# A change to a kernel

A Trainium2 kernel in raw Bass. Each change is traced through the code before it is run; then its result is given, and at the end why.

## The inputs

From the reference program:

~~~python
D_MODEL = 1024
BATCH = 1
SEQ = 256
DEPTH = 1
N_META = 16
CONV_WIDTH = 3
D_CONV = D_MODEL
CONV_GROUPS = 16
SB_HEAD_DIM = 64
SB_HEADS = 16
D_ATTN = SB_HEADS * SB_HEAD_DIM
N_BRANCH = 2
D_IN = 3 * D_CONV + 3 * D_ATTN + N_BRANCH * D_MODEL
D_FF = 2816
Q_BLOCK = 128
RMS_EPS = 1e-6
DEPTH_2 = 2
SSD_WIDTH = D_MODEL
SSD_HEAD_DIM = 64
SSD_HEADS = SSD_WIDTH // SSD_HEAD_DIM
SSD_GROUPS = 2
SSD_HEADS_PER_GROUP = SSD_HEADS // SSD_GROUPS
SSD_STATE = 64
SSD_CONV = 4
SSD_CHUNK = 128
SSD_CONV_DIM = SSD_WIDTH + 2 * SSD_GROUPS * SSD_STATE
GLA_HEADS = 8
GLA_VALUE_WIDTH = D_MODEL
GLA_KEY_WIDTH = D_MODEL // 2
GLA_HEAD_K = GLA_KEY_WIDTH // GLA_HEADS
GLA_HEAD_V = GLA_VALUE_WIDTH // GLA_HEADS
GLA_GATE_RANK = 16
GLA_GATE_NORMALIZER = 16.0
GLA_CHUNK = 64
EVEN_SPLITS = (SSD_WIDTH, SSD_CONV_DIM, SSD_HEADS, GLA_KEY_WIDTH, GLA_KEY_WIDTH, GLA_VALUE_WIDTH, GLA_GATE_RANK, GLA_VALUE_WIDTH)
EVEN_IN_WIDTH = sum(EVEN_SPLITS)
MOBA_HEADS = 16
MOBA_HEAD_DIM = 64
def setup_inputs(seed=0):
    out = dict(first_inputs(seed))
    for name, value in second_inputs(seed + 1).items():
        if name != "x":
            out[name + "_2"] = value
    return out
def setup_inputs(seed=0):
    import zlib
    import numpy as np
    out = dict(_drawn_inputs(seed))
    spreads = {}
    factors = {'b_gate': 7.532,
     'even_norm_2': 3.858,
     'even_conv_b_2': 6.131,
     'even_ssd_norm_2': 7.505,
     'even_gate_b_2': 5.795,
     'even_gla_norm_2': 8.0,
     'odd_norm_2': 8.0,
     'final_norm_2': 20.306,
     'even_d_skip_2': 22.345}
    for name, (base, spread) in spreads.items():
        noise = np.random.default_rng([zlib.crc32(name.encode()), seed]).standard_normal(out[name].shape)
        drawn = base * np.exp(spread * noise) if base else spread * noise
        out[name] = jnp.asarray(drawn.astype(out[name].dtype))
    for name, factor in factors.items():
        out[name] = (out[name] * factor).astype(out[name].dtype)
    return out
~~~

## The kernel

This version passes the check below. Parts that the changes do not touch are left out, as marked.

~~~python
from contextlib import ExitStack
import numpy as np
import concourse.bass as bass
from concourse import mybir
F32 = mybir.dt.float32
F32R = mybir.dt.float32r
I32 = mybir.dt.int32
ALU = mybir.AluOpType
ACT = mybir.ActivationFunctionType
AX_X = mybir.AxisListType.X
P = 128
D = 1024
KT = D // P
META = 16
L = 256
T = META + L
TA = META - 2
TC = TA - 2
NA = T - TA
# ... lines 20 to 23 left out
E_Z, E_XS, E_B, E_C, E_DT, E_Q, E_K, E_V, E_LR, E_G = 0, 1024, 2048, 2176, 2304, 2320, 2832, 3344, 4368, 4384
# ... lines 25 to 29 left out
def tiles_of_stream():
    out = []
    def w(stage, i, name, col, k=KT, k0=0):
        out.append((stage, i, [(name, kt, col) for kt in range(k0, k0 + k)], 1))
    def x(stage, i, name, col, n, wide):
        out.append((stage, i, [(name, kt, col + c * P) for kt in range(KT) for c in range(wide)], n))
    for i in range(KT):
        w("k", i, "w_in", 4096 + i * P)
    for i in range(2):
        x("v", i, "w_in", 5120 + i * 512, 3, 4)
    for i in range(KT):
        w("q", i, "w_in", 3072 + i * P)
        w("c", i, "w_in", 1024 + i * P)
        w("h", i, "w_in", 2048 + i * P)
        w("b", i, "w_in", i * P)
    for i in range(0, KT, 2):
        for j in (i, i + 1):
            w("gc", j, "w_in", 6144 + j * P)
            w("ga", j, "w_in", 7168 + j * P)
            w("pc", j, "w_proj_conv", j * P)
        for j in (i, i + 1):
            w("pa", j, "w_proj_attn", j * P)
    for i in range(KT):
        w("wo", i, "w_out", i * P)
    for i in range(FT):
        w("fu", i, "w_up_gate", i * P)
        w("fg", i, "w_up_gate", FF + i * P)
    for i in range(KT):
        w("fd", i, "w_down", i * P, FT)
# ... lines 59 to 73 stand in the diff
        w("eo1", i, "even_w_out_2", i * P)
    for i in range(KT):
        w("eo2", i, "even_w_out_2", i * P, k0=KT)
    for i in range(KT):
        w("mk", i, "odd_w_in_2", 1024 + i * P)
    for i in range(2):
        x("mv", i, "odd_w_in_2", 2048 + i * 512, 2, 4)
    for i in range(KT + MZ_LAG):
        if i < KT:
            w("mq", i, "odd_w_in_2", i * P)
        if i >= MZ_LAG:
            w("mz", i - MZ_LAG, "odd_w_in_2", 3072 + (i - MZ_LAG) * P)
    for i in range(KT):
        w("mo", i, "odd_w_out_2", i * P)
    return out
BPC = 8
CW = BPC * P
STREAM = tiles_of_stream()
FIRST_BLOCK, FIRST_OUT = {}, {}
_b = _o = 0
for _s, _i, _blocks, _n in STREAM:
    FIRST_BLOCK[_s, _i], FIRST_OUT[_s, _i] = _b, _o
    _b += len(_blocks)
# ... lines 97 to 100 left out
BLOCKS_OF = {(s, i): len(b) for s, i, b, n in STREAM}
OUTS_OF = {(s, i): n for s, i, b, n in STREAM}
# ... lines 103 to 114 left out
for _s, _i, _blocks, _n in STREAM:
# ... lines 116 to 120 left out
def build(nc, xT, params, weights, masks, gate_w2, out, scratch):
    with ExitStack() as ctx:
# ... lines 123 to 125 left out
        def S(name):
            if name not in sems:
                sems[name] = ctx.enter_context(nc.semaphore(name))
            return sems[name]
# ... lines 130 to 144 left out
        arena = sb("arena", ARENA)
# ... lines 146 to 150 left out
        xhi, xlo, H = v3(xhi_t[:], KT), v3(xlo_t[:], KT), v3(h_t[:], KT)
# ... lines 152 to 207 left out
        zs = A5(2, L)
        gs = A5(4, L)
# ... lines 210 to 228 left out
        eg = A10(2, L)
# ... lines 230 to 257 left out
            def sig(self, ins, name, k=1):
                ins.then_inc(S(name), k)
                self.n[name] = self.n.get(name, 0) + k
                self.last = (name, self.n[name])
                return ins
            def step(self, ins):
                return self.sig(ins, self.own)
            def settle(self):
                if self.last:
                    self.eng.wait_ge(S(self.last[0]), self.last[1])
# ... lines 268 to 272 left out
        for s_, i_, b_, n_ in STREAM:
            f = FIRST_BLOCK[s_, i_]
            for j in range(len(b_)):
                if (f + j) % BPC == BPC - 1:
                    if j == len(b_) - 1:
                        freed[(f + j) // BPC] = ("out_ready", FIRST_OUT[s_, i_] + n_)
                    elif n_ > 1:
                        parts += 1
                        freed[(f + j) // BPC] = ("chunk_read", parts)
                    else:
                        parts += 1
                        freed[(f + j) // BPC] = ("chunk_read", parts)
        def chunk_of(tile):
            f = FIRST_BLOCK[tile]
            return [c for c in range(f // BPC, (f + BLOCKS_OF[tile]) // BPC + 1)
                    if f <= c * BPC + BPC - 1 < f + BLOCKS_OF[tile]]
        taken = {}
        cnt = {}
        for s_, i_, b_, n_ in STREAM:
            name = {"gc": "gate_raw", "ga": "gate_raw", "pc": "conv_merged", "pa": "att_merged", "wo": "mout_ready",
                    "fd": "mout_ready", "fu": "u_ready", "fg": "ffn_y", "es": "small_ready", "ez": "z_half",
                    "eg": "z_half", "ev": "v_taken", "eb": "conv_in",
                    "ec": "conv_in", "ex": "conv_in", "eo1": "eo1_taken", "eo2": "h_ready", "mo": "h_ready", "mz": "mz_half"}.get(s_, "out_taken")
            for o in range(n_):
                if name == "h_ready" and s_ == "eo2" and i_ == 0:
# ... lines 298 to 304 stand in the diff
        @block.sync
        def _(sp_):
            half = KT // 2 * T
            for c in range(NCHUNKS):
                if c < 2:
                    sp_.dma_start(h_t[:, c * half:(c + 1) * half], xT[:, c * half:(c + 1) * half]).then_inc(
                        S(f"load_x{c}"), 16)
                if c >= RAW:
                    sp_.wait_ge(S("lo_ready"), c - RAW + 1)
                s = c % RAW
                sp_.dma_start(raw[:, s * CW:(s + 1) * CW], weights[c]).then_inc(S(f"raw{s}"), 16)
            for i in OUT_ORDER[0::2]:
                sp_.wait_ge(S("final"), OUT_ORDER.index(i) + 1)
                sp_.dma_start(out[:, i, :], mout[:, i, 0:L]).then_inc(S("stored"), 16)
            sp_.wait_ge(S("stored"), 16 * KT)
        @block.gpsimd
        def _(pool):
            g = Steps(pool, "pool_step")
            g.sig(nc.gpsimd.memset(keysT[:, :, T:3 * P], 0.0), "zeroed")
            g.sig(nc.gpsimd.memset(vals[:, 2, :], 0.0), "zeroed")
            def add_normed(first, t0):
                for kt in range(1, KT):
                    pool.wait_ge(S("normed"), first + kt + 1)
# ... lines 328 to 364 left out
            def gla_products(p):
# ... lines 366 to 373 left out
                for e in range(2):
                    rows = slice(64 * e, 64 * e + 64)
                    g.settle()
                    g.step(nc.gpsimd.tensor_tensor(qg[rows, k, e, :], eg[rows, k, :], e_q[rows, k, :], ALU.mult))
# ... lines 378 to 408 left out
        def _(act):
# ... lines 410 to 427 left out
            def feed(tile):
                for _ in chunk_of(tile):
                    split_hi()
# ... lines 431 to 440 left out
            def inverse_rms(dst, width, total, nth, src=None, cols=None):
                act.wait_ge(S("sums_ready"), nth)
                src = bank(SSB)[:, 0:width] if src is None else src
                a.step(A(dst, src, ACT.Ln, scale=1.0 / total, bias=epsb))
                a.settle()
                a.sig(A(dst, dst, ACT.Exp, scale=-0.5), "rms_ready")
# ... lines 447 to 495 left out
            for i in range(0, KT, 2):
                for j in (i, i + 1):
                    for k, s_ in enumerate(("gc", "ga")):
                        if (s_, j) != ("gc", 0):
                            feed((s_, j))
# ... lines 501 to 542 left out
            def tap(tile, ct, dst):
                n = CONVS.index(tile)
                act.wait_ge(S("conv_in"), n + 1)
                a.sig(A(dst, scr2[:, n % 2, 0:L], ACT.Identity, scale=pcol("even_conv", ct),
                        bias=pcol("even_conv_b", ct)), "conv_tap")
            def gate_logs(n):
# ... lines 549 to 551 left out
                for k in range(2):
                    b_ = bank(4)[:, L * k:L * k + L]
                    a.step(A(gtmp[:, k, :], b_, ACT.Abs, bias=pcol("gate_b", 2 * n + k), scale=-1.0))
                for k in range(2):
                    b_ = bank(4)[:, L * k:L * k + L]
                    a.step(A(grel[:, k, :], b_, ACT.Relu, bias=pcol("gate_b", 2 * n + k), scale=-1.0))
# ... lines 558 to 561 left out
            def half_tanh(tile, src):
                if tile in CONVS:
                    act.wait_ge(S("xconv"), CONVS.index(tile) + 1)
                else:
                    act.wait_ge(S("z_half"), taken[FIRST_OUT[tile]][1])
                a.sig(A(th[:, HALF[tile] % 2, :], src, ACT.Tanh), "z_tanh")
            def spread(u):
                act.dma_start(bc, scratch[2 * u:2 * u + 2, :].rearrange("(o h) t -> o h t", o=1)
                              .partition_broadcast(P)).then_inc(S("spread"), 16)
            feed(("es", 0))
            feed(("eb", 0))
            act.wait_ge(S("small_ready"), 1)
            a.step(A(small1[0:16, :], sm[0:16, :], ACT.Abs, bias=pcol("dt_bias")[0:16]))
            a.step(A(small2[0:16, :], sm[0:16, :], ACT.Relu, bias=pcol("dt_bias")[0:16]))
            a.step(A(acol[0:16, 0:1], pcol("a_log")[0:16], ACT.Exp))
            act.wait_ge(S("act_step"), a.n["act_step"] - 2)
            a.step(A(small1[0:16, :], small1[0:16, :], ACT.Exp, scale=-1.0))
            a.settle()
            a.sig(A(small1[0:16, :], small1[0:16, :], ACT.Ln, bias=one[0:16]), "dt_ln")
            feed(("ec", 0))
            tap(("eb", 0), 8, bT)
            gate_logs(0)
            act.wait_ge(S("acs_ready"), 1)
            act.dma_start(scratch, acs[0:16, :]).then_inc(S("bc_out"), 16)
# ... lines 586 to 599 stand in the diff
            a.step(A(rcol[:, 1:2], bank(6)[:, P:P + 1], ACT.Copy))
            a.sig(A(tkc, bank(6)[:, 256:512].rearrange("p (a b) -> p a b", a=2), ACT.Copy), "tkc_ready")
            a.settle()
            half_tanh(("ex", 1), xs[:, 1, :])
            def decays(u):
                act.wait_ge(S("spread"), 16 * (u + 1))
                need(act, "y_ready", u - 1)
                for h in (2 * u, 2 * u + 1):
                    for t in range(2):
                        w_ = slice(0, L) if t == 0 else slice(L, CC)
                        a.step(A(dec[:, h % 4, w_], bc[:, h % 2, P * t:L], ACT.Relu,
                                 bias=tkc[:, t, LR_ROW + h:LR_ROW + h + 1], scale=-1.0))
                done = a.n["act_step"]
                for n, h in enumerate((2 * u, 2 * u + 1)):
                    act.wait_ge(S("act_step"), done - 2 + 2 * n)
                    a.sig(A(dec[:, h % 4, :], dec[:, h % 4, :], ACT.Exp, scale=-1.0), "decay_exp")
                if u + 1 < KT:
                    spread(u + 1)
            def take_values(p):
                need(act, "gla_o", p - 1)
                for o in range(2):
                    n = FIRST_OUT["ev", p] + o
                    act.wait_ge(S("out_ready"), n + 1)
                    a.sig(A(vb[:, p % 2, o, :], bank(BANK_OF[n])[:, 0:L], ACT.Copy, scale=rcol[:, o:o + 1]), "v_taken")
            def take_keys(p):
                act.wait_ge(S("klT_ready"), p + 1)
                need(act, "kv_ready", p - 1)
                a.sig(A(klt[:, p % 2].rearrange("p a b -> p (a b)"), bank(6)[:, 0:L], ACT.Copy), "klt_ready")
            def ssd_high(u):
# ... lines 629 to 632 left out
            def gla_exps(p):
# ... lines 634 to 641 left out
                a.sig(A(eg[:, k, :], gcs[:, p, :], ACT.Exp, scale=-1.0 / 16), "gla_exp")
# ... lines 643 to 645 left out
            def gla_rms(p):
                exp_and_ln()
                act.wait_ge(S("gla_sums"), p + 1)
                need(act, "gla_og", 2 * p)
                a.settle()
                a.step(A(orv, bank(4), ACT.Ln, scale=1.0 / P, bias=epsb))
                a.settle()
                a.sig(A(orv, orv, ACT.Exp, scale=-0.5), "gla_rms")
            def gla_high(p):
                for h in (2 * p, 2 * p + 1):
                    act.wait_ge(S("gla_og"), h + 1)
                    a.sig(A(ehi[:, KT + h, :], gs[:, h % 4, :], ACT.Copy), "go_hi")
            feed(("ev", 0))
            decays(0)
            for p in range(4):
                u = 2 * p
                if p:
                    feed(("eq", p))
                    feed(("ek", p))
                    gla_squares(p - 1)
                gla_exps(p)
                if p:
                    feed(("ev", p))
# ... lines 669 to 679 stand in the diff
                ssd_high(u)
                if p < 3:
                    feed(("ex", u + 2))
                    tap(("ex", u + 2), u + 2, xs[:, u + 2, :])
                    half_tanh(("ex", u + 2), xs[:, u + 2, :])
                if p == 0:
                    gate_logs(1)
                feed(("ez", u + 1))
                half_tanh(("ez", u + 1), zs[:, 1, :])
                if p < 3:
                    decays(u + 2)
                feed(("eg", u + 1))
                half_tanh(("eg", u + 1), gs[:, (u + 1) % 4, :])
                ssd_high(u + 1)
                if p < 3:
                    feed(("ex", u + 3))
                    tap(("ex", u + 3), u + 3, xs[:, u + 3, :])
                    half_tanh(("ex", u + 3), xs[:, u + 3, :])
            gla_squares(3)
            exp_and_ln()
            feed(("eo1", 0))
            inverse_rms(rpost[:, 0:L], L, D, 6)
            gla_rms(3)
# ... lines 703 to 715 left out
            def soft_exp(j):
                for h in (2 * j, 2 * j + 1):
                    act.wait_ge(S("m_max"), h + 1)
                    q, s_ = h % 4, mst[:, h % 4, :]
                    a.step(A(pr[:, q, 0:P], pr[:, q, 0:P], ACT.Exp, scale=-1.0, bias=s_[:, 0:1],
                             accum_out=s_[:, 2:3]))
                    a.sig(A(pr[:, q, P:CC], pr[:, q, P:CC], ACT.Exp, scale=-1.0, bias=s_[:, 1:2],
                            accum_out=s_[:, 3:4]), "m_exp")
# ... lines 724 to 760 left out
        def _(dve):
            d = Steps(dve, "dve_step")
            V = nc.vector
            nxt = [0]
            TT, STT, TS = V.tensor_tensor, V.scalar_tensor_tensor, V.tensor_scalar
# ... lines 766 to 774 left out
            def feed(tile):
                for _ in chunk_of(tile):
                    split_lo()
            def result(tile, o=0, width=NA):
                n = FIRST_OUT[tile] + o
                dve.wait_ge(S("out_ready"), n + 1)
                return bank(BANK_OF[n])[:, 0:width]
            def x_low_of(kt, gain, t0, base):
                dve.wait_ge(S("x_hi"), base + kt + 1)
                d.sig(STT(out=xlo[:, kt, t0:T], in0=H[:, kt, t0:T], scalar=pcol(gain, kt),
# ... lines 785 to 795 left out
            for i in range(KT):
                r = result(("k", i), 0, T)
# ... lines 798 to 805 left out
            for i in range(2):
# ... lines 807 to 809 left out
                for o in range(3):
                    n = P if o < 2 else T - L
                    r = result(("v", i), o, 512)
# ... lines 813 to 815 left out
            def fail(h):
# ... lines 817 to 819 left out
                d.step(STT(out=fz[:, h % 2, :], in0=bank(4 + h % 2)[:, 0:ZC], scalar=0.0, in1=sp[:, h % 2, :],
# ... lines 821 to 823 left out
            def log_weight(h):
                dve.wait_ge(S("loga_ready"), h + 1)
                d.settle()
                d.sig(STT(out=fz[:, h % 2, :], in0=bank(4 + h % 2)[:, 0:ZC], scalar=0.0, in1=mask("stick_neg"),
# ... lines 828 to 836 left out
            for p in range(KT):
                r = result(("q", p), 0, NA)
                need(dve, "z_ready", p - 1)
                d.sig(STT(out=qpair[:, p % 2, TA:T], in0=r, scalar=0.125, in1=rinv[:, TA:T],
# ... lines 841 to 845 left out
                r = result(("c", p), 0, T - TC)
# ... lines 847 to 849 left out
                r = result(("h", p), 0, T - TC)
# ... lines 851 to 859 left out
                for j in (1, 2):
                    d.settle()
                    d.step(STT(out=c_, in0=ch[:, TC + j:T - 2 + j], scalar=pcol("conv_mix", KT * j + p), in1=c_,
# ... lines 863 to 866 left out
                r = result(("b", p), 0, NA)
# ... lines 868 to 876 left out
            def gate_raw(s, i, j):
                r = result((s, i), 0, NA)
# ... lines 879 to 881 left out
            def conv_branch(i):
                r = result(("pc", i), 0, NA)
# ... lines 884 to 890 left out
            for i in range(0, KT, 2):
# ... lines 892 to 898 left out
                for j in (i, i + 1):
                    r = result(("pa", j), 0, NA)
# ... lines 901 to 911 left out
            def out_tiles(stage, t0, base):
                for i in range(KT):
                    for _ in chunk_of((stage, i))[:-1]:
                        split_lo()
                    r = result((stage, i), 0, T - t0)
# ... lines 917 to 921 left out
            def post_norm(nth, gain_post, gain_pre, base, t0):
                dve.wait_ge(S("rms_ready"), nth)
                d.settle()
                def low(kt):
                    dve.wait_ge(S("x_hi"), base + kt + 1)
                    d.sig(STT(out=xlo[:, kt, t0:T], in0=H[:, kt, t0:T], scalar=pcol(gain_pre, kt),
                              in1=xhi[:, kt, t0:T].bitcast(F32), op0=ALU.mult, op1=ALU.subtract), "x_split")
                for kt in range(KT):
                    m = mout[:, kt, t0:T]
                    d.sig(STT(out=m, in0=m, scalar=pcol(gain_post, kt), in1=rpost[:, t0:T], op0=ALU.mult, op1=ALU.mult),
# ... lines 932 to 943 left out
            for i in range(FT):
                u, c_ = fu[:, i % 2, :], fcv[:, i % 2, :]
                r = result(("fu", i), 0, NA)
# ... lines 947 to 951 left out
                for j in (1, 2):
                    d.settle()
                    ins = STT(out=c_, in0=u[:, j:L + j], scalar=pcol("conv_ffn", FT * j + i), in1=c_,
                              op0=ALU.mult, op1=ALU.add)
                    d.sig(ins, "u_conv") if j == 2 else d.step(ins)
                r = result(("fg", i), 0, L)
# ... lines 958 to 968 left out
            dve.wait_ge(S("rms_ready"), 5)
            rL = rinv[:, META:T]
            r = result(("es", 0), 0, L)
            d.sig(TT(sm, r, rL, ALU.mult), "small_ready")
            feed(("es", 0))
            def conv_in(tile):
                r = result(tile, 0, L)
                d.settle()
                d.sig(TT(scr2[:, CONVS.index(tile) % 2, 3:3 + L], r, rL, ALU.mult), "conv_in")
            def conv_rest(tile, ct, dst):
                n = CONVS.index(tile)
                dve.wait_ge(S("conv_tap"), n + 1)
                for j in (1, 2, 3):
                    d.settle()
                    ins = STT(out=dst, in0=scr2[:, n % 2, j:L + j], scalar=pcol("even_conv", 10 * j + ct), in1=dst,
                              op0=ALU.mult, op1=ALU.add)
                    d.sig(ins, "xconv") if j == 3 else d.step(ins)
            def convolve(tile, ct, dst):
                conv_in(tile)
                feed(tile)
                conv_rest(tile, ct, dst)
            def z_full(tile, dst, src=None, name="dve_step", rows=slice(0, P)):
                src = dst if src is None else src
# ... lines 992 to 997 stand in the diff
                    d.sig(V.tensor_tensor_scan(gcs[:, 2 * n + k, :], mask("restart"), gtmp[:, k, :], 0.0, ALU.mult,
                                               ALU.add), "decay_sum")
            conv_in(("eb", 0))
            feed(("eb", 0))
            conv_in(("ec", 0))
            dve.wait_ge(S("dt_ln"), 1)
            d.step(TT(scans[0:16, :], small2[0:16, :], small1[0:16, :], ALU.add))
            d.step(TS(acol[0:16, 1:2], acol[0:16, 0:1], -1.0, None, ALU.mult))
            d.settle()
            d.step(TS(small2[0:16, :], scans[0:16, :], acol[0:16, 1:2], None, ALU.mult))
            d.settle()
            d.sig(V.tensor_tensor_scan(acs[0:16, :], mask("ones")[0:16, 0:L], small2[0:16, :], 0.0, ALU.mult, ALU.add),
                  "acs_ready")
            d.settle()
            d.sig(V.tensor_copy(scans[LR_ROW:LR_ROW + 16, :], acs[0:16, :]), "scans_ready")
            feed(("ec", 0))
# ... lines 1014 to 1027 stand in the diff
                need(dve, "gla_qk", p - 1)
                d.sig(STT(out=e_q[:, p % 2, :], in0=r, scalar=0.125, in1=rL, op0=ALU.mult, op1=ALU.mult), "out_taken")
            def take_keys(p):
                r = result(("ek", p), 0, L)
                d.sig(TT(e_k[:, p % 2, :], r, rL, ALU.mult), "out_taken")
            take_queries(0)
# ... lines 1034 to 1049 stand in the diff
                dtv = tkc[:, :, 2 * u:2 * u + 2].unsqueeze(3).to_broadcast([P, 2, 2, 64])
                d.sig(TT(xd.rearrange("p t (h c) -> p t h c", c=64),
                         bank(5)[:, 0:L].rearrange("p (t h c) -> p t h c", t=2, c=64), dtv, ALU.mult), "xd_ready")
            def ssd_y(u):
                dve.wait_ge(S("y_ready"), u + 1)
                d.sig(STT(out=xs[:, u, :], in0=xs[:, u, :], scalar=pcol("d_skip", u), in1=bank(5)[:, 0:L],
                          op0=ALU.mult, op1=ALU.add), "ssd_y")
            def gate_y(u):
                d.settle()
                d.sig(TT(xs[:, u, :], xs[:, u, :], zs[:, u % 2, :], ALU.mult), "yz_ready")
            def ssd_low(u):
                dve.wait_ge(S("ye_hi"), u + 1)
                d.sig(STT(out=elo[:, u, :], in0=xs[:, u, :], scalar=pcol("ssd_norm", u),
                          in1=ehi[:, u, :].bitcast(F32), op0=ALU.mult, op1=ALU.subtract), "ye_split")
            def gla_scores(p):
                dve.wait_ge(S("sc_ready"), p + 1)
                for t in range(2):
                    ins = V.copy_predicated(sc[:, t, :], mask("chunk").bitcast(I32), bank(6)[:, L * t:L * t + L])
                    d.sig(ins, "sc_taken") if t else d.step(ins)
            def gla_states(p):
                dve.wait_ge(S("kv_ready"), p + 1)
                kv = [bank((6, 4)[n % 2])[:, P * n:P * n + P] for n in range(3)]
                d.step(V.tensor_copy(st[:, 0, :], kv[0]))
                for n in (1, 2):
                    d.settle()
                    ins = STT(out=st[:, n, :], in0=st[:, n - 1, :], scalar=eg[:, p % 2, 64 * n + 63:64 * n + 64],
                              in1=kv[n], op0=ALU.mult, op1=ALU.add)
                    d.sig(ins, "st_ready") if n == 2 else d.step(ins)
            def gla_norm(p):
                dve.wait_ge(S("gla_rms"), p + 1)
                for hh in range(2):
                    w_ = slice(L * hh, L * hh + L)
                    ins = STT(out=orv[:, w_], in0=bank(6)[:, w_], scalar=pcol("gla_norm"), in1=orv[:, w_],
                              op0=ALU.mult, op1=ALU.mult)
                    d.sig(ins, "gla_on") if hh else d.step(ins)
                d.settle()
                for hh in range(2):
                    g_ = gs[:, (2 * p + hh) % 4, :]
                    d.sig(TT(g_, g_, orv[:, L * hh:L * hh + L], ALU.mult), "gla_og")
            def gla_low(p):
                for h in (2 * p, 2 * p + 1):
                    dve.wait_ge(S("go_hi"), h + 1)
                    d.sig(TT(elo[:, KT + h, :], gs[:, h % 4, :], ehi[:, KT + h, :].bitcast(F32), ALU.subtract),
                          "go_split")
            dve.wait_ge(S("tkc_ready"), 1)
            for p in range(4):
                u = 2 * p
                if p:
                    take_queries(p)
                    gla_states(p - 1)
                    feed(("eq", p))
                    z_full(("ex", u + 1), xs[:, u + 1, :], name="xsilu")
                    ssd_args(u)
                    take_keys(p)
                    feed(("ek", p))
                else:
                    ssd_args(0)
# ... lines 1107 to 1130 stand in the diff
                    conv_rest(("ex", u + 2), u + 2, xs[:, u + 2, :])
                z_half(("ez", u + 1), zs[:, 1, :])
                feed(("ez", u + 1))
                ssd_low(u)
                if p < 3:
                    z_full(("ex", u + 2), xs[:, u + 2, :], name="xsilu")
                z_half(("eg", u + 1), gs[:, (u + 1) % 4, :])
                ssd_y(u + 1)
                if p:
                    gla_scores(p)
                feed(("eg", u + 1))
                z_full(("ez", u + 1), zs[:, 1, :])
                gate_y(u + 1)
                z_full(("eg", u + 1), gs[:, (u + 1) % 4, :])
                ssd_low(u + 1)
                if p == 0:
                    decay_sums(1)
                    gla_scores(0)
                if p < 3:
                    convolve(("ex", u + 3), u + 3, xs[:, u + 3, :])
            gla_states(3)
            def residual(stage, then):
                for i in range(KT):
                    r = result((stage, i), 0, L)
# ... lines 1155 to 1162 left out
            for i in range(KT):
                r = result(("eo1", i), 0, L)
                t_ = zs[:, i % 2, :]
# ... lines 1166 to 1177 left out
            for i in range(KT):
                r = result(("mk", i), 0, L)
                d.sig(TT(mkT[:, i, :], r, rL, ALU.mult), "out_taken")
# ... lines 1181 to 1185 left out
            for i in range(2):
# ... lines 1187 to 1189 left out
                for o in range(2):
                    r = result(("mv", i), o, 512)
                    d.sig(TS(mval[:, o, 512 * i:512 * i + 512], r, rcol[:, o:o + 1], None, ALU.mult), "out_taken")
                split_lo()
            def scores_max(j):
                dve.wait_ge(S("s_ready"), j + 1)
                for h in (2 * j, 2 * j + 1):
                    s_, t_ = pr[:, h % 4, :], mst[:, h % 4, :]
                    b_ = bank(4 + 2 * (j % 2) + h % 2)
                    for t in range(2):
                        w_ = slice(0, P) if t == 0 else slice(P, CC)
                        ins = V.tensor_tensor_reduce(out=s_[:, w_], in0=b_[:, w_], in1=mask("causal_neg")[:, w_],
# ... lines 1202 to 1204 left out
            def normalise(j):
# ... lines 1206 to 1210 left out
                for h in (2 * j, 2 * j + 1):
                    s_, t_ = pr[:, h % 4, :], mst[:, h % 4, :]
                    for t in range(2):
                        w_ = slice(0, P) if t == 0 else slice(P, CC)
                        ins = TS(s_[:, w_], s_[:, w_], t_[:, 6 + t:7 + t], None, ALU.mult)
# ... lines 1216 to 1223 left out
            for i in range(KT + 1):
                if i >= 1:
                    scores_max(i - 1)
                if i < KT:
                    r = result(("mq", i), 0, L)
                    need(dve, "s_ready", i - 1)
                    d.sig(STT(out=mqp[:, i % 2, :], in0=r, scalar=0.125, in1=rL, op0=ALU.mult, op1=ALU.mult),
# ... lines 1231 to 1236 left out
                if i >= MZ_LAG:
                    j = i - MZ_LAG
                    r = result(("mz", j), 0, L)
                    d.settle()
                    d.sig(STT(out=mz[:, j % 2, :], in0=r, scalar=0.5, in1=rL, op0=ALU.mult, op1=ALU.mult), "mz_half")
# ... lines 1242 to 1244 left out
                if i >= MZ_LAG:
                    dve.wait_ge(S("mz_tanh"), j + 1)
                    d.step(STT(out=mzs[:, j % 4, :], in0=mzs[:, j % 4, :], scalar=1.0, in1=mz[:, j % 2, :],
# ... lines 1248 to 1254 left out
            d.sig(STT(out=mout[:, KT - 1, 0:L], in0=H[:, KT - 1, META:T], scalar=pcol("final_norm", KT - 1), in1=rL,
                      op0=ALU.mult, op1=ALU.mult), "final")
            for i in range(KT - 1):
                d.sig(TT(mout[:, i, 0:L], mout[:, i, 0:L], rL, ALU.mult), "final")
        @block.tensor
        def _(pe):
# ... lines 1261 to 1267 left out
            def project(tile, hi, lo, a, b, ready=None, toks=None):
                f, nb, no = FIRST_BLOCK[tile], BLOCKS_OF[tile], FIRST_OUT[tile]
                for o in range(OUTS_OF[tile]):
                    bank_free(no + o)
                step = 1 if toks is None else nb // KT
                for j in range(0, nb, step):
                    c, kt = (f + j) // BPC, j // step
                    at = (c % RING) * CW + ((f + j) % BPC) * P
                    if (f + j) % BPC == 0 or j == 0:
                        pe.wait_ge(S("lo_ready"), c + 1)
                    if ready is not None:
                        ready(kt)
                    first, last = j == 0, j + step >= nb
                    outs = [None] if toks is None else toks
                    for o, tok in enumerate(outs):
                        for n, (w_, x_) in enumerate(((whi, hi), (whi, lo), (wlo, hi))):
                            wt = w_[:, at:at + step * P]
                            s0, s1 = first and n == 0, last and n == 2
                            if tok is None:
                                ins = mm(bank(BANK_OF[no])[:, 0:b - a], wt, x_[:, kt, a:b], start=s0, stop=s1)
                            else:
                                t0, t1 = tok
                                ins = mm(bank(BANK_OF[no + o])[0:t1 - t0, 0:step * P], x_[:, kt, t0:t1], wt,
                                         start=s0, stop=s1)
                        if last:
                            ins.then_inc(S("out_ready"), 1)
                    if (f + j + step) % BPC == 0 and not last:
                        ins.then_inc(S("chunk_read"), 1)
            def project_together(tiles, hi, lo, spans, ready, after=None):
                for tile in tiles:
                    bank_free(FIRST_OUT[tile])
                for kt in range(KT):
                    ready(kt)
                    for tile, (a, b) in zip(tiles, spans):
# ... lines 1302 to 1307 left out
                        for n, (w_, x_) in enumerate(((whi, hi), (whi, lo), (wlo, hi))):
# ... lines 1309 to 1321 left out
            def rinv_by_token(starts, nth):
                pe.wait_ge(S("rms_ready"), nth)
                for n, (t0, t1) in enumerate(starts):
# ... lines 1325 to 1327 left out
            toksL = [(META, META + P), (META + P, T)]
# ... lines 1329 to 1334 left out
            for i in range(2):
                project(("v", i), xhi, xlo, 0, T, toks=toks3)
            def scores(p):
                pe.wait_ge(S("out_taken"), Q_TAKEN[p])
                need(pe, "loga_taken", 2 * p)
                for n, (c0, k0, t0) in enumerate(SEG):
# ... lines 1341 to 1357 left out
            def attend(p):
                pe.wait_ge(S("a_ready"), 2 * p + 2)
                need(pe, "att_split", p - 1)
                for n, (c0, k0, t0) in enumerate(SEG):
# ... lines 1362 to 1406 left out
                    S("sums_ready"), 1)
            for i in range(KT):
                project(("wo", i), yhi[:, MERGED], ylo[:, MERGED], 0, NA,
                        (lambda kt: pe.wait_ge(S("merged_split"), kt + 1)) if i == 0 else None)
            out_sums(1, KT, TA)
            project_together([("fu", 0), ("fg", 0), ("fu", 1)], xhi, xlo, [(TA, T), (META, T), (TA, T)], x_ready(KT))
            sums(2 * KT, TA, T, 3)
            project(("fg", 1), xhi, xlo, META, T)
            for i in range(2, FT):
                project(("fu", i), xhi, xlo, TA, T)
                project(("fg", i), xhi, xlo, META, T)
            for i in range(KT):
                project(("fd", i), fhi, flo, 0, L,
                        (lambda kt: pe.wait_ge(S("ffn_split"), kt + 1)) if i == 0 else None)
            out_sums(2, 3 * KT, META)
            project_together([("es", 0), ("eb", 0), ("ec", 0)], xhi, xlo, [(META, T)] * 3, x_ready(2 * KT))
            sums(4 * KT, META, T, 5)
            def low_ranks(n):
                for k in range(2):
                    i = 2 * n + k
                    ins = mm(bank(4)[:, L * k:L * k + L], gw2[:, P * i:P * i + P], sm, start=True, stop=True)
                ins.then_inc(S("lowrank"), 1)
            project(("ex", 0), xhi, xlo, META, T)
# ... lines 1430 to 1435 stand in the diff
            pe.wait_ge(S("scans_ready"), 1)
            for t in range(2):
# ... lines 1438 to 1444 stand in the diff
                for t in range(2):
# ... lines 1446 to 1451 stand in the diff
                for t in range(2):
                    ins = tr(bank(5)[:, P * t:P * t + P], xs[:, u, P * t:P * t + P], ident)
                ins.then_inc(S("xT_ready"), 1)
            def ssd_heads(u):
                pe.wait_ge(S("xd_ready"), u + 1)
                for h in (2 * u, 2 * u + 1):
                    pe.wait_ge(S("m_ready"), h + 1)
                    rows = slice(64 * (h % 2), 64 * (h % 2) + 64)
                    for t in range(2):
                        ins = mm(bank(5)[rows, P * t:L], xd[:, t, rows], dec[:, h % 4, (0, L)[t]:(L, CC)[t]],
                                 start=t == 0, stop=t == 1, skip_group_check=True)
                ins.then_inc(S("y_ready"), 1)
            def ssd_sums():
                pe.wait_ge(S("sum_part"), KT - 1)
                mm(bank(SSB)[:, 0:L], ones, sqacc, start=True, stop=True).then_inc(S("sums_ready"), 1)
            def turn_keys(p):
                pe.wait_ge(S("gla_kl"), p + 1)
                need(pe, "gla_on", p)
                for t in range(2):
                    ins = tr(bank(6)[:, P * t:P * t + P], kb[:, p % 2, P * t:P * t + P], ident)
                ins.then_inc(S("klT_ready"), 1)
            def gla_scores(p):
                pe.wait_ge(S("gla_qk"), p + 1)
# ... lines 1475 to 1492 left out
            def gla_out(p):
                pe.wait_ge(S("st_ready"), p + 1)
                ob = bank(6).rearrange("p (e t) -> p e t", e=2)
                for t in range(2):
                    for e in range(2):
                        mm(ob[:, e, P * t:P * t + P], vb[:, p % 2, t, P * e:P * e + P], sc[:, t, P * e:P * e + P],
                           start=t == 0 and e == 0, stop=False, skip_group_check=True)
                for n in (1, 2, 3):
                    ins = mm(ob[:, :, 64 * n:64 * n + 64], st[:, n - 1, :], qg[:, p % 2, :, 64 * n:64 * n + 64],
                             start=False, stop=n == 3, skip_group_check=True)
                ins.then_inc(S("gla_o"), 1)
            def gla_sums(p):
                pe.wait_ge(S("gla_sq"), p + 1)
                mm(bank(4), ones, osq, start=True, stop=True).then_inc(S("gla_sums"), 1)
            pe.wait_ge(S("tkc_ready"), 1)
            for p in range(4):
                u = 2 * p
                if p:
                    project(("eq", p), xhi, xlo, META, T)
                    turn_x(u)
                    gla_kv(p - 1)
                    project(("ek", p), xhi, xlo, META, T)
                    gla_out(p - 1)
# ... lines 1516 to 1536 stand in the diff
                gla_scores(p)
                if p < 3:
                    project(("ex", u + 3), xhi, xlo, META, T)
            gla_kv(3)
            def ssd_out(i):
                project(("eo1", i), ehi, elo, 0, L,
                        (lambda kt: pe.wait_ge(S("ye_split"), kt + 1)) if i == 0 else None)
            ssd_out(0)
            ssd_sums()
            gla_out(3)
            ssd_out(1)
            gla_sums(3)
            for i in range(2, KT):
                ssd_out(i)
            for i in range(KT):
                project(("eo2", i), ehi[:, KT:], elo[:, KT:], 0, L,
                        (lambda kt: pe.wait_ge(S("go_split"), kt + 1)) if i == 0 else None)
            project(("mk", 0), xhi, xlo, META, T, x_ready(3 * KT))
            out_sums(3, 5 * KT, META)
            for i in range(1, KT):
                project(("mk", i), xhi, xlo, META, T)
            rinv_by_token(toksL, 7).then_inc(S("rinv_T"), 1)
            for i in range(2):
                project(("mv", i), xhi, xlo, META, T, toks=toksL)
# ... lines 1561 to 1578 left out
            def m_attend(j):
                pe.wait_ge(S("p_taken"), 2 * j + 2)
                b_ = bank(4 + 2 * (j % 2))
                for t, (c0, c1) in enumerate(((0, L), (L, CC))):
                    for e in range(2):
                        h, rows = 2 * j + e, slice(64 * e, 64 * e + 64)
                        ins = mm(b_[rows, P * t:L], mval[:, t, 64 * h:64 * h + 64], prT[:, e, c0:c1],
# ... lines 1586 to 1640 left out
def kernel(**inputs):
# ... lines 1642 to 1644 left out
    mats = {k: f[k][0] for k in ("w_in", "w_proj_conv", "w_proj_attn", "w_out", "w_up_gate", "w_down", "even_w_in_2",
                                 "even_w_out_2", "odd_w_in_2", "odd_w_out_2")}
    small = np.zeros((D, P), np.float32)
    small[:, 0:16] = mats["even_w_in_2"][:, E_DT:E_DT + 16]
    small[:, LR_ROW:LR_ROW + 16] = mats["even_w_in_2"][:, E_LR:E_LR + 16]
# ... lines 1650 to 1652 left out
    for _, _, blocks, _ in STREAM:
# ... lines 1654 to 1683 left out
~~~

## The check

Each version is built for the chip and then run in the instruction-level simulator with its race detector on. The run must end, and the outputs must be finite and agree with the reference within bounds. A version can fail by a data race, a semaphore race, a deadlock, NaN or inf, wrong values, a read of memory that it has not written, or a refusal by the build. The simulator fills memory that was never written with NaN and refuses most reads of bytes that still belong to an earlier tile.

## Change 1, to the kernel above

~~~diff
--- before.py
+++ after.py
@@ -59,15 +59,18 @@
     w("es", 0, "small", 0)
     w("eb", 0, "even_w_in_2", E_B)
     w("ec", 0, "even_w_in_2", E_C)
-    for i in (0, 1):
-        w("ex", i, "even_w_in_2", E_XS + i * P)
+    w("ex", 0, "even_w_in_2", E_XS)
+    w("ez", 0, "even_w_in_2", E_Z)
+    w("eg", 0, "even_w_in_2", E_G)
+    w("ex", 1, "even_w_in_2", E_XS + P)
     for p in range(4):
         w("eq", p, "even_w_in_2", E_Q + p * P)
         w("ek", p, "even_w_in_2", E_K + p * P)
         x("ev", p, "even_w_in_2", E_V + p * 256, 2, 2)
         for u in (2 * p, 2 * p + 1):
-            w("ez", u, "even_w_in_2", E_Z + u * P)
-            w("eg", u, "even_w_in_2", E_G + u * P)
+            if u:
+                w("ez", u, "even_w_in_2", E_Z + u * P)
+                w("eg", u, "even_w_in_2", E_G + u * P)
             if u + 2 < KT:
                 w("ex", u + 2, "even_w_in_2", E_XS + (u + 2) * P)
     for i in range(KT):
@@ -298,7 +301,9 @@
                     cnt[name] = 2 * KT
                 cnt[name] = cnt.get(name, 0) + 1
                 taken[FIRST_OUT[s_, i_] + o] = (name, cnt[name])
-        HALF = {t: n for n, t in enumerate((s_, i_) for s_, i_, b_, n_ in STREAM if s_ in ("eb", "ec", "ex", "ez", "eg"))}
+        FIRST_HALVES = [("eb", 0), ("ec", 0), ("ez", 0), ("ex", 0), ("eg", 0), ("ex", 1)]
+        HALVES = [(s_, i_) for s_, i_, b_, n_ in STREAM if s_ in ("eb", "ec", "ex", "ez", "eg")]
+        HALF = {t: n for n, t in enumerate(FIRST_HALVES + [t for t in HALVES if t not in FIRST_HALVES])}
         CONVS = [t for t in HALF if t[0] in ("eb", "ec", "ex")]
         K_TAKEN = [taken[FIRST_OUT["ek", p]][1] for p in range(4)]
         OUT_ORDER = [KT - 1] + list(range(KT - 1))
@@ -586,14 +591,19 @@
             feed(("ex", 0))
             tap(("ec", 0), 9, cvo)
             half_tanh(("eb", 0), bT)
-            feed(("ex", 1))
+            feed(("ez", 0))
             tap(("ex", 0), 0, xs[:, 0, :])
             half_tanh(("ec", 0), cvo)
+            feed(("eg", 0))
             act.wait_ge(S("bc_out"), 16)
             spread(0)
-            feed(("eq", 0))
+            act.wait_ge(S("xsilu"), 1)
+            half_tanh(("ez", 0), zs[:, 0, :])
+            feed(("ex", 1))
             tap(("ex", 1), 1, xs[:, 1, :])
             half_tanh(("ex", 0), xs[:, 0, :])
+            feed(("eq", 0))
+            half_tanh(("eg", 0), gs[:, 0, :])
             feed(("ek", 0))
             act.wait_ge(S("rinv_T"), 2)
             a.step(A(rcol[:, 0:1], bank(6)[:, 0:1], ACT.Copy))
@@ -669,11 +679,13 @@
                 take_values(p)
                 if p:
                     gla_rms(p - 1)
-                feed(("ez", u))
-                half_tanh(("ez", u), zs[:, 0, :])
+                if p:
+                    feed(("ez", u))
+                    half_tanh(("ez", u), zs[:, 0, :])
                 decays(u + 1)
-                feed(("eg", u))
-                half_tanh(("eg", u), gs[:, u % 4, :])
+                if p:
+                    feed(("eg", u))
+                    half_tanh(("eg", u), gs[:, u % 4, :])
                 if p:
                     gla_high(p - 1)
                 take_keys(p)
@@ -992,6 +1004,10 @@
                 n = HALF[tile]
                 dve.wait_ge(S("z_tanh"), n + 1)
                 d.sig(STT(out=dst, in0=th[rows, n % 2, :], scalar=1.0, in1=src, op0=ALU.add, op1=ALU.mult), name)
+            def z_half(tile, dst):
+                r = result(tile, 0, L)
+                d.settle()
+                d.sig(STT(out=dst, in0=r, scalar=0.5, in1=rL, op0=ALU.mult, op1=ALU.mult), "z_half")
             def decay_sums(n):
                 dve.wait_ge(S("gate_sp"), n + 1)
                 for k in range(2):
@@ -1014,14 +1030,19 @@
             conv_rest(("eb", 0), 8, bT)
             conv_in(("ex", 0))
             feed(("ex", 0))
+            z_half(("ez", 0), zs[:, 0, :])
+            feed(("ez", 0))
             conv_rest(("ec", 0), 9, cvo)
             z_full(("eb", 0), bT, name="xsilu")
+            z_half(("eg", 0), gs[:, 0, :])
+            feed(("eg", 0))
             conv_in(("ex", 1))
             feed(("ex", 1))
             decay_sums(0)
             for g_ in range(2):
                 r = slice(64 * g_, 64 * g_ + 64)
                 z_full(("ec", 0), cT[r, g_, :], cvo[r], "xsilu" if g_ else "dve_step", r)
+            z_full(("ez", 0), zs[:, 0, :])
             conv_rest(("ex", 0), 0, xs[:, 0, :])
             def take_queries(p):
                 r = result(("eq", p), 0, L)
@@ -1034,16 +1055,13 @@
             feed(("eq", 0))
             conv_rest(("ex", 1), 1, xs[:, 1, :])
             z_full(("ex", 0), xs[:, 0, :], name="xsilu")
+            z_full(("eg", 0), gs[:, 0, :])
             take_keys(0)
             feed(("ek", 0))
             z_full(("ex", 1), xs[:, 1, :], name="xsilu")
             for g_ in range(2):
                 dve.wait_ge(S("cb_ready"), g_ + 1)
                 d.sig(TT(cb[:, g_, :], bank(4 + g_)[:, 0:CC], mask("causal"), ALU.mult), "cb_taken")
-            def z_half(tile, dst):
-                r = result(tile, 0, L)
-                d.settle()
-                d.sig(STT(out=dst, in0=r, scalar=0.5, in1=rL, op0=ALU.mult, op1=ALU.mult), "z_half")
             def ssd_args(u):
                 dve.wait_ge(S("xT_ready"), u + 1)
                 d.settle()
@@ -1107,24 +1125,21 @@
                 feed(("ev", p))
                 if p:
                     ssd_y(u)
-                z_half(("ez", u), zs[:, 0, :])
-                if p:
+                    z_half(("ez", u), zs[:, 0, :])
                     gla_norm(p - 1)
-                feed(("ez", u))
-                if p:
+                    feed(("ez", u))
                     ssd_args(u + 1)
-                z_half(("eg", u), gs[:, u % 4, :])
-                feed(("eg", u))
-                if p == 0:
-                    ssd_y(0)
-                z_full(("ez", u), zs[:, 0, :])
-                gate_y(u)
-                z_full(("eg", u), gs[:, u % 4, :])
-                if p:
+                    z_half(("eg", u), gs[:, u % 4, :])
+                    feed(("eg", u))
+                    z_full(("ez", u), zs[:, 0, :])
+                    gate_y(u)
+                    z_full(("eg", u), gs[:, u % 4, :])
                     gla_low(p - 1)
                 if p < 3:
                     conv_in(("ex", u + 2))
                 if p == 0:
+                    ssd_y(0)
+                    gate_y(0)
                     ssd_args(1)
                 if p < 3:
                     feed(("ex", u + 2))
@@ -1430,6 +1445,8 @@
             pe.wait_ge(S("load_gate"), 16)
             pe.wait_ge(S("small_ready"), 1)
             low_ranks(0)
+            project(("ez", 0), xhi, xlo, META, T)
+            project(("eg", 0), xhi, xlo, META, T)
             project(("ex", 1), xhi, xlo, META, T)
             project(("eq", 0), xhi, xlo, META, T)
             rinv_by_token(toksL, 5)
@@ -1438,7 +1455,6 @@
                 ins = tr(bank(6)[:, 256 + P * t:256 + P * t + P], scans[:, P * t:P * t + P], ident)
             ins.then_inc(S("rinv_T"), 1)
             project(("ek", 0), xhi, xlo, META, T)
-            project(("ev", 0), xhi, xlo, META, T, toks=toksL)
             pe.wait_ge(S("xsilu"), 2)
             pe.wait_ge(S("gate_ln"), 1)
             for g_ in range(2):
@@ -1446,6 +1462,7 @@
                     ins = mm(bank(4 + g_)[:, (0, L)[t]:(L, CC)[t]], bT[:, P * t:P * t + P], cT[:, g_, P * t:L],
                              start=t == 0, stop=t == 1, skip_group_check=True)
                 ins.then_inc(S("cb_ready"), 1)
+            project(("ev", 0), xhi, xlo, META, T, toks=toksL)
             def turn_x(u):
                 pe.wait_ge(S("xsilu"), 2 + u + 1)
                 need(pe, "ssd_y", u)
@@ -1516,21 +1533,19 @@
                     project(("ev", p), xhi, xlo, META, T, toks=toksL)
                     ssd_heads(u)
                     gla_sums(p - 1)
-                project(("ez", u), xhi, xlo, META, T)
-                if p:
+                    project(("ez", u), xhi, xlo, META, T)
                     turn_x(u + 1)
+                    project(("eg", u), xhi, xlo, META, T)
                 else:
                     pe.wait_ge(S("cb_taken"), 2)
                     turn_x(0)
-                project(("eg", u), xhi, xlo, META, T)
-                if p == 0:
+                    project(("ex", 2), xhi, xlo, META, T)
                     ssd_heads(0)
                     low_ranks(1)
+                    turn_x(1)
                 turn_keys(p)
-                if p < 3:
+                if 0 < p < 3:
                     project(("ex", u + 2), xhi, xlo, META, T)
-                if p == 0:
-                    turn_x(1)
                 project(("ez", u + 1), xhi, xlo, META, T)
                 ssd_heads(u + 1)
                 project(("eg", u + 1), xhi, xlo, META, T)
~~~

### Trace

1. The hunks, in order.
- Stream: `ez0` and `eg0` move between `ex0` and `ex1`; the loop skips them at u=0. Chunk, output and bank numbering shift.
- `HALF`: explicit order eb0=0, ec0=1, ez0=2, ex0=3, eg0=4, ex1=5, then the rest. This sets the slot of `th` and the wait value on `z_tanh`.
- ACT prologue: new feeds, `act.wait_ge(S("xsilu"), 1)`, tanh of ez0 and eg0.
- ACT loop: the ez/eg work of `u` only for p>0.
- DVE: `z_half` defined earlier; ez0/eg0 halves and fulls in the prologue (`zs`, `gs`).
- DVE loop: p=0 loses ez0/eg0; `ssd_y(0)` and `gate_y(0)` move after `conv_in(("ex", 2))`.
- PE prologue: projects ez0, eg0; ev0 moves after the `cb` products (banks 4, 5).
- PE loop: p=0 becomes turn_x(0), ex2, ssd_heads(0), low_ranks(1), turn_x(1), turn_keys(0).

2. Stream order against the engines. Stream: es, eb, ec, ex0, ez0, eg0, ex1, eq0, ek0, ev0, ex2, ez1, eg1, ex3. PE projects es/eb/ec together, then ex0, ez0, eg0, ex1, eq0, ek0, ev0, ex2, ez1, eg1, ex3. ACT feeds: es, eb, ec, ex0, ez0, eg0, ex1, eq0, ek0, ev0, then ex2, ez1, eg1, ex3. DVE feeds read the same. All four lists agree.

3. `HALF` against the tanh order. ACT issues tanh eb, ec, ez0, ex0, eg0, ex1, ex2, ez1, eg1, ex3, giving `z_tanh` 1 to 10. `z_full` waits `n + 1`: eb 1, ec 2, ez0 3, ex0 4, eg0 5, ex1 6, ex2 7. Counts agree. `CONVS` stays eb, ec, ex0, ex1, ..., so `xconv` and `conv_tap` indices are unchanged. `z_half` values: ez0 1, eg0 2, ez1 3, in DVE order too.

4. Does the reordering deadlock? DVE at `z_half(("ez", 0))` needs PE's ez0, though `feed(("ez", 0))` stands after it. The same form stands at es: `r = result(("es", 0), 0, L)` comes before `feed(("es", 0))`, and the DVE counter `nxt` suggests that feeds split later chunks; the prefetch itself is in left-out lines. ACT's wait `xsilu >= 1` needs `z_full(eb)`, which follows `conv_rest(ec)`, which needs `conv_tap` 2; ACT has issued both tap(ec) and tanh(eb) before. `z_full(ez0)` needs `z_tanh` 3, issued before anything on ACT that needs `conv_rest(ex0)`. `half_tanh(ex0)` waits `xconv` 3, after `z_full(ez0)`. No cycle appears.

5. The p=0 loop. PE: turn_x(0), ex2, ssd_heads(0) (needs `xd_ready` 1 and `m_ready` 2), turn_x(1), which has `need(pe, "ssd_y", u)`. DVE: conv_in(ex2) is satisfied by PE's ex2, which precedes ssd_heads(0); then `ssd_y(0)` on `y_ready` 1, `gate_y(0)`, `ssd_args(1)` on `xT_ready` 2. ACT's take_keys(0) waits `klT_ready`, after turn_x(1), and nothing DVE needs up to `ssd_y(0)` comes after that on ACT. This advances.

6. `th` has two slots, selected by `HALF[tile] % 2`. Tanh n overwrites what `z_full` of n-2 reads. Each pair needs an order from DVE back to ACT, since the overview page of the Trainium skill says that engines run in parallel and synchronise only through semaphores.
- n=2 (ez0, slot 0), earlier reader `z_full(eb)`: `act.wait_ge(S("xsilu"), 1)` is the increment of that very instruction. Ordered.
- n=3 (ex0, slot 1), earlier readers the two `z_full(ec)`: ACT waits `xconv >= 3`, set by `conv_rest(ex0)`, which DVE issues after them and after a settle. Ordered.
- n=4 (eg0, slot 0), earlier reader `z_full(ez0)`: `z_half >= 2` comes too early, because z_half(eg0) is issued before z_full(ez0). But ACT has already passed `xconv >= 3` for ex0; `conv_rest(ex0)` starts with `d.settle()`, which waits on z_full(ez0)'s `dve_step`. Ordered.

7. n=5 (ex1, slot 1): the earlier reader is now `z_full(("ex", 0), ...)` with n=3, reading `th[rows, 1, :]`. In the version before, ex1 was n=3 and its earlier reader was ec. The wait is `act.wait_ge(S("xconv"), CONVS.index(tile) + 1)`, so `xconv >= 4`, which the last tap of `conv_rest(("ex", 1), 1, xs[:, 1, :])` meets. DVE order is
`feed(("eq", 0))`, `conv_rest(("ex", 1), ...)`, `z_full(("ex", 0), ...)`, `z_full(("eg", 0), ...)`, `take_keys(0)`.
So `xconv` reaches 4 before z_full(ex0) is issued. That wait does not cover the read.

8. Does some other path put z_full(ex0) before ACT's tanh(ex1)? Its own increment is `xsilu` 3; the next DVE increments are `dve_step` from eg0, `out_taken` from take_keys(0), then feed(ek0).
- ACT between tanh(ex0) and tanh(ex1): `feed(eq0)`, tanh(eg0) on `z_half` 2, `feed(ek0)`, `rinv_T >= 2`, two copies, settle, tanh(ex1). None waits `xsilu` 3.
- `rinv_T` 2 comes from PE after eq0 and the `scans` transposes; PE has waited `scans_ready` 1 and not `xsilu`. PE's `xsilu >= 2` wait follows ek0 and is met by eb and ec anyway; `xsilu >= 3` is in turn_x(0), later still.
- `feed(ek0)` on ACT: `split_hi` is left out. It may wait for PE to release a chunk, at most one that ek0 used. PE's ek0 needs low splits and a free output bank. The low halves it needs cannot come from DVE's feed(ek0), which itself stands after take_keys(0) and so after ek0's result. A free bank comes from a tile before ek0; the last, eq0, is taken in take_queries(0), ahead of z_full(ex0).
Every DVE event that can reach ACT by these routes is at or before `xconv` 4. The path does not exist.

9. The consequence: ACT's write of `th[:, 1, :]` by tanh(ex1) and DVE's read of it in z_full(ex0) have no order. In time DVE probably reads first, since PE's eq0 stands in ACT's way, so values may well be right. A race detector goes by order, not by luck: a write after read on SBUF that nothing orders.

10. The following slots. n=6 (ex2, slot 0) overwrites what z_full(eg0) read: `xconv >= 5` follows it by far. n=7 (ez1, slot 1) overwrites ex1's: z_half(ez1) is issued after z_full(ex1). Ordered.

11. Others, briefly. `scr2`: conv_in(ex1) writes slot 1 after conv_rest(ec). Banks 4 and 5 for `cb`: PE still waits `gate_ln` 1 before writing and `cb_taken` 2 before turn_x(0). New operands are the same forms as before; `rL` and `z_half` are defined before use. Whether the earlier first writes of `zs` and `gs` meet arena space still in use is decided in left-out lines.

12. Weighing: deadlock and counts close. The fault on `th` slot 1 between z_full(ex0) and tanh(ex1) holds on every schedule as a missing order, and the new `xsilu` wait covers only slot 0. Forecast: the race detector reports a data race on `th`.

Verdict before the run: it fails with a data race (chance of passing: 7 in 100).

### Result

The version failed with a data race.

~~~text
RaceCondition: Single-core race (core 0)
WRITE(arena) without proper synchronization with prior op READ(arena) which is DVE instruction #547, but this WRITE is only synchronized with DVE instructions through #546.
Prior Instruction I-4294 : DVE TensorScalarPtr wait:S[z_tanh]>=4 out=[dt.float32@arena_set:[[17600, 128], [1, 256]]] in=[dt.float32@arena_set+6144:[[17600, 128], [1, 256]], 1, dt.float32@arena_set:[[17600, 128], [1, 256]]] op0=AluOpType.add reverse0=False op1=AluOpType.mult reverse1=False apply_transpose=False is_tensor_scalar_addr=False is_scalar_tensor_tensor=True is_tensor_tensor_scan=False negate_second_output=False  update:S[xsilu]++1
Current Instruction I-2156 : ACT Activation wait:S[xconv]>=4 out=[dt.float32@arena_set+6144:[[17600, 128], [1, 256]]] in=[dt.float32@arena_set+256:[[17600, 128], [1, 256]], 0, 1, 0] func=ActivationFunctionType.Tanh  update:S[z_tanh]++1
~~~

## Trying a fix

Steps 7 to 9 found this: DVE #547, `z_full(("ex", 0), ...)`, reads `th` slot 1 and raises `xsilu` to 3; ACT's tanh of ex1 overwrites it after `xconv` 4 alone. A wait for `xsilu` 3 before that tanh supplies the order and keeps the changed schedule.

~~~diff
--- before.py
+++ after.py
@@ -611,4 +611,5 @@
             a.sig(A(tkc, bank(6)[:, 256:512].rearrange("p (a b) -> p a b", a=2), ACT.Copy), "tkc_ready")
             a.settle()
+            act.wait_ge(S("xsilu"), 3)
             half_tanh(("ex", 1), xs[:, 1, :])
             def decays(u):
~~~

The third `xsilu` increment belongs to the reader itself, so slot 1 is free when ACT writes. That reader needs tanh of ex0, tap of ex1 and the eq0 result, all issued before the new wait, so no cycle appears. The fourth increment needs `z_tanh` 6 and follows the wait. The risk left is a fault hidden later: the moved p=0 work, or `zs` and `gs` written early in an arena whose layout is left out. Chance of passing: 77 in 100.

The patched version passed the check.

The run confirms that waiting for the read's own increment removes the race, and that the moved p = 0 work, the counts and the arena space hold under the check; the patched version was not run on a chip. The patch cures the fault. It gives up the overlap of ex1's tanh with `z_full` of ex0. Issuing that `z_full` before `conv_rest(("ex", 1), 1, xs[:, 1, :])` would also order them; that was not run.

## Why change 1 failed

The deciding rule, which the message itself shows, is that a wait covers the signalling engine's instructions only through the one whose increment meets it. The kernel before the change had ex0 and ex1 at neighbouring indices, so in different slots; slot 1's earlier reader was the `z_full` of ec, which came before the taps of ex1.

A chip is exposed too: the architecture overview page of the Trainium skill says that engines synchronise only through semaphores and calls unsynced concurrent access a real hazard. Whether values would actually change is not run.

The trace in hindsight. Step 7 decided it, by finding that `xconv` reaches 4 before `z_full` of ex0 is issued; step 8 closed the other paths.

Two points need correction. Step 8's "two copies": three stand there, two into `rcol` and one into `tkc`. Step 9's "since PE's eq0 stands in ACT's way" does not carry its conclusion: DVE waits for eq0 as well, in `take_queries(0)`, so eq0 does not show that DVE reads first.

Step 8 rested on left-out `split_hi` and bank lines; the message's "only synchronized with DVE instructions through #546" settles that doubt. Step 4's prefetch was a guess from `nxt`. The patched version's pass settles the doubts on deadlock, counts and arena space under the check.

To carry over. When a change renumbers users of a two-slot buffer, recompute for each new write which read last used that slot, and check that the write's own wait, an earlier wait of its engine or a chain of waits through another engine is met only once that read is done. A wait met by the instruction just before the read does not order it, while in step 6 the write for eg0 is ordered by the earlier `xconv >= 3`, though its own wait on `z_half` comes too early.
